# A change to a kernel

A Trainium2 kernel in Tile. Each change is traced through the code before it is run; then its result is given, and at the end why.

## The inputs

From the reference program:

~~~python
D_MODEL = 1024
BATCH = 1
SEQ = 512
DEPTH = 1
GRID_W = 64
HEAD_DIM = 64
A_HEADS = D_MODEL // (2 * HEAD_DIM)
A_KV_HEADS = A_HEADS // 4
A_WINDOW = 128
A_BLOCK = 128
B_HEADS = D_MODEL // (2 * HEAD_DIM)
B_KH_MAX = 8
B_KW = 16
D_FF = 4 * D_MODEL
EPS = 1e-6
A_WIDTH = A_HEADS * HEAD_DIM
A_KV_WIDTH = A_KV_HEADS * HEAD_DIM
B_WIDTH = B_HEADS * HEAD_DIM
IN_WIDTH = A_WIDTH + 2 * A_KV_WIDTH + 3 * B_WIDTH + 2 * D_MODEL
DEPTH_2 = 2
N_Q_HEADS = 8
N_KV_HEADS = 2
GQA_GROUP = N_Q_HEADS // N_KV_HEADS
ATTN_WIDTH = N_Q_HEADS * HEAD_DIM
KV_WIDTH = N_KV_HEADS * HEAD_DIM
N_CONV_GROUPS = 8
CONV_WIDTH = N_CONV_GROUPS * HEAD_DIM
MIX_WIDTH = ATTN_WIDTH + CONV_WIDTH
CONV_K = 3
WINDOW = 128
BLOCK = 128
D_FF_2 = 2816
NORM_EPS = 1e-6
Q_END = ATTN_WIDTH
K_END = Q_END + KV_WIDTH
V_END = K_END + KV_WIDTH
CB_END = V_END + CONV_WIDTH
CC_END = CB_END + CONV_WIDTH
CH_END = CC_END + CONV_WIDTH
IN_WIDTH_2 = CH_END
_drawn_inputs = setup_inputs
def setup_inputs(seed=0):
    out = dict(first_inputs(seed))
    for name, value in second_inputs(seed + 1).items():
        if name != "x":
            out[name + "_2"] = value
    return out
def setup_inputs(seed=0):
    import zlib
    import numpy as np
    out = dict(_drawn_inputs(seed))
    spreads = {}
    factors = {'norm_mix': 5.75,
     'b_gate': 21.407,
     'sink': 8.0,
     'rpb': 4.143,
     'attn_sink_2': 3.43,
     'norm_mlp': 6.297}
    for name, (base, spread) in spreads.items():
        noise = np.random.default_rng([zlib.crc32(name.encode()), seed]).standard_normal(out[name].shape)
        drawn = base * np.exp(spread * noise) if base else spread * noise
        out[name] = __import__('jax').numpy.asarray(drawn.astype(out[name].dtype))
    for name, factor in factors.items():
        out[name] = (out[name] * factor).astype(out[name].dtype)
    return out
~~~

## The kernel

This version passes the check below. Parts that the changes do not touch are left out, as marked.

~~~python
from contextlib import ExitStack
import numpy as np
import concourse.bass as bass
import concourse.tile as tile
from concourse import mybir
from concourse._compat import with_exitstack
F32 = mybir.dt.float32
F32R = mybir.dt.float32r
AF = mybir.ActivationFunctionType
ALU = mybir.AluOpType
PSUM = bass.MemoryType.PSUM
P = 128
S = 512
H = S // 2
D = 1024
KC = D // P
HD = 64
EPS = 1e-6
BIG = 1.0e30
QS = HD ** -0.5
UNIT = 1024
RAW_BUFS = 5
RING = 7
AHEAD = 5
LAG1, LAG2 = 1, 2
MID = 0.5
SLACK = (0.3, 0.2)
STEP = 2
WAIT = (1, 0)
NORM = {"mlp": (8, 10), (0, "ffn1"): (6, 8), (0, "ffn2"): (7, 10), (1, "ffn1"): (7, 10), (1, "ffn2"): (7, 10)}
PLAIN = {"mlp": 1, (0, "ffn1"): 2, (0, "ffn2"): 1, (1, "ffn1"): 1, (1, "ffn2"): 1}
ORDER = [0, 1, 4, 2, 5, 3, 6, 7]
VEC_NAMES = [("norm_mix", 0), ("norm_mlp", 0), ("norm_final", None),
             ("ffn1_norm_2", 0), ("ffn1_norm_2", 1), ("mix_norm_2", 0), ("mix_norm_2", 1),
             ("ffn2_norm_2", 0), ("ffn2_norm_2", 1), ("final_norm_2", None)]
VEC = {v: i for i, v in enumerate(VEC_NAMES)}
V_BG = 8 * len(VEC_NAMES)
V_CV = V_BG + 16
V_N = V_CV + 24
PRODUCTS = (1, 2, 6, 7, 5, 4, 3)
MIX1_HEAD = [("qa", 0), ("ka",), ("va",)]
FILL_AB = [("qa", 1), ("qa", 3), ("ga", 0), ("ga", 1), ("qa", 2), ("ga", 2), ("vb", 0), ("ga", 3), ("ga", 4),
# ... lines 43 to 45 left out
GB_ORDER = []
# ... lines 47 to 50 left out
FILL_C = [("q", 1), ("cc", 0), ("ch", 0), ("q", 2), ("cb", 0), ("cc", 1), ("ch", 1), ("q", 3), ("cc", 3),
          ("cb", 1), ("cc", 2), ("ch", 2), ("cb", 2), ("ch", 3), ("cb", 3)]
def cut(sizes):
    ends = np.cumsum(sizes)
    return [list(range(e - n, e)) for e, n in zip(ends, sizes)]
SLICES1 = cut([4, 4, 6, 6, 6, 6])
SLICES2 = cut([4, 6, 5, 7])
def ffn_order(name, slices, pairs):
    steps = []
    first = pairs(slices[0])
    plain = min(PLAIN[name], len(first) - 1)
    todo = [("R", p, j) for p in first[:plain] for j in range(4)]
    todo += [("P", p, k) for p in first[plain:] for k in PRODUCTS]
    for i, step in enumerate(todo):
        steps += [("norm", h) for h in range(2) if NORM[name][h] == i] + [step]
    for s in range(1, len(slices)):
        ps = pairs(slices[s])
        atoms = [("D", s - 1, n, part) for n in range(KC) for part in range(2)]
        wait = WAIT[slices is SLICES2] if s == 1 else 0
        places, done = 3 * len(ps) - wait, 0
        for i, p in enumerate(ps):
            for j, group in enumerate(((1, 2), (6, 7), (5, 4))):
                steps += [("P", p, k) for k in group]
                upto = len(atoms) * max(0, 3 * i + j + 1 - wait) // places
                steps += atoms[done:upto]
                done = upto
            steps.append(("P", p, 3))
    s = len(slices) - 1
    steps += [("D", s, n, 0) for n in ORDER[:2]]
    for i in range(KC):
        steps += [("D", s, ORDER[i], 1)] + [("D", s, n, 0) for n in ORDER[i + 2:i + 3]]
    return steps
def pairs1(ms):
    return [ms[i] for i in range(0, len(ms), 2)]
def pairs2(ms):
    return list(ms)
def _two_heads(base, c):
    a = np.arange(HD)
    return np.concatenate([base + HD * c + a, base + HD * (c + 4) + a])
def _block(base, c):
    return base + P * c + np.arange(P)
# ... lines 92 to 96 left out
    def tile_(key, arr, layer, r, c, parts=(0, 1)):
        blocks[key] = (arr, layer, r, [c])
        items.extend((key, p) for p in parts)
    for key in MIX1_HEAD + FILL_AB + GB_ORDER:
# ... lines 101 to 110 left out
    def ffn(name, slices, pairs, ups, down, layer):
        for step in ffn_order(name, slices, pairs):
            if step[0] in ("P", "R"):
                key = (name,) + step[:2]
                blocks[key] = (None, layer, rows, ups(step[1]))
                items.append((key, step[2]))
            elif step[0] == "D":
                key = (name, "D", step[1], step[2])
                blocks[key] = (down, layer, np.concatenate([_block(0, k) for k in slices[step[1]]]), [_block(0, step[2])])
                items.append((key, step[3]))
# ... lines 121 to 134 left out
    for key, _ in items:
        if key in where:
            continue
        arr, layer, r, cols = blocks[key]
# ... lines 139 to 151 left out
def pair_unit(unit, blocks):
    return unit[0][0] in ("w_up", "ffn1_wg_2", "ffn1_wu_2", "ffn2_wg_2", "ffn2_wu_2")
def dist_a():
    d = np.abs(np.arange(P)[:, None] + P - np.arange(3 * P)[None, :]).astype(np.float32)
    return np.where(d <= 128, d, BIG).astype(np.float32)
def dist_c():
    d = np.arange(P)[:, None] + P - np.arange(2 * P)[None, :]
    return np.where((d >= 0) & (d < 128), d, BIG).astype(np.float32)
def mask_b():
    out = np.zeros((P, 2, 48), np.float32)
    for v, i in enumerate((0, 3)):
        c = np.arange(16) + 16 * i
        start = np.clip(c - 8, 0, 48)
        ca = np.arange(48) + 16 * (i - 1)
        ok = (ca[None] >= start[:, None]) & (ca[None] < start[:, None] + 16)
        out[:, v] = np.repeat(np.where(ok, 0.0, -BIG).astype(np.float32), 8, axis=0)
    return out.reshape(P, 2 * 48)
@with_exitstack
def two_blocks(ctx, tc, plan, xT, wstream, vecs, sinks, rpb_g, dists, masks, outT):
    nc = tc.nc
    items, blocks, units, where = plan
    cst = ctx.enter_context(tc.tile_pool(name="cst", bufs=1))
    slot_p = ctx.enter_context(tc.tile_pool(name="slot", bufs=1))
    raw_p = ctx.enter_context(tc.tile_pool(name="raw", bufs=RAW_BUFS))
    wt_p = ctx.enter_context(tc.tile_pool(name="wt", bufs=RING))
    ft_p = ctx.enter_context(tc.tile_pool(name="ft", bufs=5))
    at_p = ctx.enter_context(tc.tile_pool(name="at", bufs=3))
    sm_p = ctx.enter_context(tc.tile_pool(name="sm", bufs=3))
    acc_p = ctx.enter_context(tc.tile_pool(name="acc", bufs=3, space=PSUM))
    y_p = ctx.enter_context(tc.tile_pool(name="yp", bufs=1, space=PSUM))
    sp_p = ctx.enter_context(tc.tile_pool(name="sp", bufs=2, space=PSUM))
    ctx.enter_context(tc.manual_schedule())
    xt = cst.tile([P, KC, S], F32, name="xt")
    x = [xt[:, n, :] for n in range(KC)]
    whole, slot = [None] * 52, [None] * 52
    def use_slot(i, dtype):
        whole[i] = slot_p.tile([P, S if i < 50 else 768], dtype, tag=f"r{i}", name=f"r{i}")
        slot[i] = whole[i][:, :S]
        return slot[i]
    for i in range(52):
        use_slot(i, F32R)
    inv = cst.tile([P, S], F32, name="inv")
    inv2 = cst.tile([P, S], F32, name="inv2")
    vec = cst.tile([P, V_N], F32, name="vec")
    ident = cst.tile([P, P], F32, name="ident")
    ones = cst.tile([P, P], F32, name="ones")
    onec = cst.tile([P, 1], F32, name="onec")
    dummy = cst.tile([P, 1], F32, name="dummy")
    epst = cst.tile([P, 1], F32, name="epst")
    dst = cst.tile([P, 640], F32, name="dst")
    msk = cst.tile([P, 2, 48, 1], F32, name="msk")
    snk = cst.tile([P, 3, 8], F32, name="snk")
    nsnk = cst.tile([P, 3, 8], F32, name="nsnk")
    hbg = cst.tile([P, 16], F32, name="hbg")
    gfg = cst.tile([P, KC], F32, name="gfg")
    sqa = inv
    free = list(range(16, 52))
    plain = set()
    def take(n, late=False):
        ids = [i for i in free if i >= 28] if late else list(free)
        got = ids[:n]
        assert len(got) == n, "no free slot"
        for i in got:
            free.remove(i)
        return got
    def give(ids):
        for i in ids:
            if i in plain:
                plain.remove(i)
                use_slot(i, F32R)
        free.extend(ids)
        free.sort()
    def as_f32(i):
        plain.add(i)
        return use_slot(i, F32)
    def pair_of(ids):
        return slot[ids[0]], slot[ids[1]]
    xh = [slot[2 * n] for n in range(KC)]
# ... lines 230 to 234 left out
        lo, hi = slice(0, H), slice(H, S)
# ... lines 236 to 240 left out
    raw, ready, live, sums_of, uses, combined = {}, {}, set(), {}, {}, set()
    for key, _ in items:
        for u, _ in where[key]:
            uses[u] = uses.get(u, 0) + 1
    def load_unit():
        u = st["unit"]
        if u >= len(units):
            return
        st["unit"] += 1
        w = sum(len(b[2]) for b in units[u])
        r = raw_p.tile([P, UNIT], F32, tag="raw", name=f"raw{u}")
        src = wstream[st["off"]: st["off"] + P * w].rearrange("(p f) -> p f", p=P)
        st["off"] += P * w
        nc.sync.dma_start(r[:, :w], src)
        raw[u] = r
    def parts_of(key, part):
        nk = len(blocks[key][2]) // P
        h = nk // 2
        return (0, h) if part == 0 else (h, nk)
# ... lines 260 to 263 left out
        key, part = items[idx]
# ... lines 265 to 273 left out
    def split_item(idx):
        key, part = items[idx]
        combine(idx)
        h = wt_p.tile([P, S], F32R, tag="wh", name=f"wh{idx}")
        lo = wt_p.tile([P, S], F32R, tag="wl", name=f"wl{idx}")
# ... lines 279 to 295 left out
        ready[idx] = (h, lo)
        for u, _ in where[key]:
# ... lines 298 to 307 left out
    def split_to(idx):
        oldest = min(live) if live else st["next"]
        idx = min(idx, oldest + RING - 1, len(items) - 1)
        while st["split"] <= idx:
            split_item(st["split"])
            st["split"] += 1
    def item(key, part, ahead=None):
        idx = st["next"]
        assert items[idx] == (key, part), (items[idx], (key, part))
        live.add(idx)
        split_to(idx + (AHEAD if ahead is None else ahead))
        st["next"] += 1
        return idx
    def done(idx):
        live.discard(idx)
        ready.pop(idx)
    class hid_of:
        def __init__(self, hid, ms):
            self.hid, self.ms = hid, ms
        def __len__(self):
            return len(self.ms)
        def __getitem__(self, k):
            return pair_of(self.hid[self.ms[k]])
    class Tile:
        def __init__(self, key, opnd, pool=None):
            self.key, self.opnd, self.n, self.got = key, opnd, 0, {}
            self.left = [b - a for a, b in (parts_of(key, 0), parts_of(key, 1))]
            pool, tag = pool or (acc_p, "acc")
            name = "_".join(str(k) for k in key).replace("(", "").replace(")", "")
            self.ps = bank(name) if tag == "sp" else pool.tile([P, S], F32, tag=tag, name=name)
        def fetch(self, part):
            self.got[part] = item(self.key, part)
        def mm(self, order):
            for kc in order:
                part = 0 if kc < parts_of(self.key, 0)[1] else 1
                for p in range(part + 1):
                    if p not in self.got:
                        self.fetch(p)
                h, lo = ready[self.got[part]]
                k0, k1 = parts_of(self.key, part)
                c = slice((kc - k0) * P, (kc - k0) * P + P)
                hx, lx = self.opnd[kc]
                self.n += 1
                end = self.n == len(self.opnd)
                nc.tensor.matmul(self.ps, h[:, c], hx, start=(self.n == 1), stop=False)
                nc.tensor.matmul(self.ps, h[:, c], lx, start=False, stop=False)
                nc.tensor.matmul(self.ps, lo[:, c], hx, start=False, stop=end)
                self.left[part] -= 1
                if self.left[part] == 0:
                    done(self.got[part])
        def mm_part(self, part):
            k0, k1 = parts_of(self.key, part)
            self.mm(range(k0, k1))
    deferred, evacs, spaced = [], [], []
    def flush():
        todo, deferred[:] = deferred[:], []
        for f in todo:
            f()
    def evacuate():
        todo, evacs[:] = evacs[:], []
        for _, f in todo:
            f()
    def linear(key, opnd, evac, pool=None, before=None):
        t = Tile(key, opnd, pool)
        t.mm(range(len(opnd)))
        flush()
        if before:
            before()
        evac(t.ps)
    def halves(key, opnd, evac):
        held = {}
        n = len(opnd)
        def step(k):
            def f():
                if k == 0:
                    held["t"] = Tile(key, opnd)
                held["t"].mm(range(k, min(k + STEP, n)))
                if k + STEP >= n:
                    flush()
                    evacuate()
                    evacs.append((key, lambda: evac(held["t"].ps)))
            return f
        return [step(k) for k in range(0, n, STEP)]
    def linear2(keys, opnd, evs, order, late, after=None):
        n_e = len(order) - late
        t0 = Tile(keys[0], opnd)
# ... lines 394 to 418 left out
    def ft(name):
        return ft_p.tile([P, S], F32, tag="ft", name=name)
    def big(tag, name):
        return at_p.tile([P, 768], F32, tag=tag, name=name)
    def split_act(src, hi, lo):
        nc.scalar.copy(hi, src)
        nc.vector.tensor_tensor(lo, src, hi.bitcast(F32), ALU.subtract)
    def bank(name, wide=False):
        t = sp_p.tile([P, 1024], F32, tag="sp", name=name)
        return t if wide else t[:, :512]
    def bank_y(name):
        return y_p.tile([P, 512], F32, tag="y", name=name)
    sums, xg = {}, {}
    sq_slots, late_sums = [], []
    def square_slot():
        sq_slots.extend(take(1, late=True))
        return as_f32(sq_slots[-1])
    def squares(n, acc, key, scale=None, adder=None, apart=KC, alone=False):
        own = ORDER.index(n) >= apart
        sq = square_slot() if own else acc if n == 0 else ft(f"sq{key}{n}")
        if scale is None:
            nc.scalar.activation(sq, x[n], AF.Square)
        else:
            nc.scalar.activation(sq, x[n], AF.Square, scale=scale)
        held = sq_slots[-1:] if own else []
        def total():
            sums[key] = [acc]
            if n:
                (adder or nc.vector).tensor_tensor(acc, acc, sq, ALU.add)
            for i in held:
                sq_slots.remove(i)
                give([i])
        def add():
            if own and alone:
                sums.setdefault(key, []).append(sq)
            elif own:
                late_sums.append(total)
            else:
                total()
        return add
    def prep(n, gcols, adder=None):
        g = gcols[:, n:n + 1]
        nc.scalar.activation(xh[n], x[n], AF.Copy, scale=g)
        add = squares(n, sqa, "a", adder=adder)
        nc.vector.scalar_tensor_tensor(xl[n], x[n], g, xh[n].bitcast(F32), ALU.mult, ALU.subtract)
        add()
    def prep_last(n, gcols):
        add = squares(n, sqa, "a", apart=7, alone=True)
        nc.scalar.activation(x[n], x[n], AF.Copy, scale=gcols[:, n:n + 1])
        add()
    def prep_pairs(n, gcols, second=None):
        g = gcols[:, n:n + 1]
        s = xs[n % 4]["slots"]
        lo, hi = slice(0, H), slice(H, S)
        def square():
            return squares(n, sqa, "a", None if second is None else second[:, n:n + 1], apart=4)
        if n < 4:
            t = big("bias", f"xg{n}")
            d = t[:, 2 * H:]
            xg[n] = t[:, :S]
            nc.scalar.activation(s[0][:, lo], x[n][:, lo], AF.Copy, scale=g)
            nc.vector.tensor_tensor(d, x[n][:, hi], x[n][:, lo], ALU.subtract)
            nc.scalar.activation(s[0][:, hi], d, AF.Copy, scale=g)
            nc.vector.scalar_tensor_tensor(s[1][:, lo], x[n][:, lo], g, s[0][:, lo].bitcast(F32), ALU.mult, ALU.subtract)
            nc.scalar.activation(t[:, lo], d, AF.Copy, scale=g)
            nc.scalar.activation(t[:, hi], x[n][:, hi], AF.Copy, scale=g)
            add = square()
            nc.vector.scalar_tensor_tensor(s[1][:, hi], d, g, s[0][:, hi].bitcast(F32), ALU.mult, ALU.subtract)
        else:
            t = ft(f"t23_{n}")
            u = ft(f"t4_{n}")
            nc.scalar.activation(s[2], x[n], AF.Copy, scale=g)
            nc.vector.scalar_tensor_tensor(t.rearrange("p (a q) -> p a q", a=2), x[n][:, None, hi].to_broadcast([P, 2, H]), g,
                                           xg.pop(n - 4).rearrange("p (a q) -> p a q", a=2), ALU.mult, ALU.subtract)
            nc.scalar.copy(s[4], t)
            nc.vector.scalar_tensor_tensor(u[:, lo], x[n][:, lo], g, t[:, lo], ALU.mult, ALU.subtract)
            nc.vector.scalar_tensor_tensor(s[3], x[n], g, s[2].bitcast(F32), ALU.mult, ALU.subtract)
            nc.scalar.copy(s[6][:, lo], u[:, lo])
            nc.vector.tensor_tensor(s[5], t, s[4].bitcast(F32), ALU.subtract)
            add = square()
            nc.vector.tensor_tensor(s[6][:, hi], u[:, lo], s[6][:, lo].bitcast(F32), ALU.subtract)
        add()
        if second is not None:
            if n == 0:
                xg["f"] = square_slot()
            squares(n, xg["f"], "f", apart=4)()
    def var_of(vp, *keys):
        for m, key in enumerate(keys):
            two = sums.pop(key)
            for i in range(4):
                for j, acc in enumerate(two):
                    nc.tensor.matmul(vp[:, 4 * m + i:4 * m + i + 1], acc[:, P * i:P * i + P], onec,
                                     start=(j == 0), stop=(j == len(two) - 1))
        assert not late_sums
        give(sq_slots)
        sq_slots.clear()
        return vp
    def diagonal(v4):
        dg = ft("dg")
        nc.vector.tensor_tensor(dg.rearrange("p (i t) -> p i t", i=4), ident[:, None, :].to_broadcast([P, 4, P]),
                                v4[:, :, None].to_broadcast([P, 4, P]), ALU.mult)
        return dg
    def spread(dg, sp):
        nc.tensor.matmul(sp, ones, dg, start=True, stop=True)
        return sp
    def make_inv(new_bank=bank, copy=True):
        vp = var_of(new_bank("varp"), "a")
        v4 = sm_p.tile([P, 4], F32, tag="v4", name="v4")
        nc.scalar.activation(v4, vp[:, 0:4], AF.Sqrt, bias=epst)
        nc.vector.reciprocal(v4, v4)
        dg = diagonal(v4)
        def second():
            sp = spread(dg, new_bank("spread"))
            if copy:
                nc.scalar.copy(inv, sp)
            return sp
        return second
    def preload(func):
        nc.scalar.activation(dummy, epst, func)
    def vcols(key):
        o = 8 * VEC[key]
        return vec[:, o:o + 8]
    def make_attention(kind, q, k, v, y, bias_of, sink_idx, band):
        def keys(i):
            return [i + b for b in band if 0 <= i + b < 4]
        state = {}
        def qk(s):
            c, i = divmod(s, 4)
            ks = keys(i)
            n = P * len(ks)
            sp = bank(f"s{kind}{s}", True).rearrange("p (g k) -> p g k", g=2)
            qh, ql = q(c)
            kh, kl = k(c)
            w = max(n, 2 * P)
            sl = slice(P * ks[0], P * ks[0] + w)
            for g in range(2):
                r = slice(HD * g, HD * g + HD)
                qs = slice(P * i, P * i + P)
                for j, (a, b) in enumerate(((qh, kh), (qh, kl), (ql, kh))):
                    nc.tensor.matmul(sp[:, g, :w], a[r, qs], b[r, sl], start=(j == 0), stop=(j == 2))
            bt = bias_of(c, i)
            t = big("t", f"t{kind}{s}").rearrange("p (g k) -> p g k", g=2)
            mx = sm_p.tile([P, 8], F32, tag="mx", name=f"mx{kind}{s}")
# ... lines 562 to 574 left out
        def soft(s):
# ... lines 576 to 578 left out
            den = sm_p.tile([P, 4], F32, tag="den", name=f"den{kind}{s}")
# ... lines 580 to 582 left out
            def rest():
                if sink_idx is not None:
                    nc.vector.tensor_tensor(den[:, 0:2], den[:, 0:2], mx[:, 6:8], ALU.add)
                nc.vector.reciprocal(den[:, 2:4], den[:, 0:2])
                for g in range(2):
                    nc.vector.tensor_scalar(t[:, g, :n], t[:, g, :n], den[:, 2 + g:3 + g], None, ALU.mult)
            return rest
        def tr(s):
            t, mx, n, ks = state[s]
            pp = bank(f"pt{kind}{s}", True)
            pv = pp.rearrange("p (j g q) -> p j g q", g=2, q=P)
            for j in range(len(ks)):
                for g in range(2):
                    nc.tensor.transpose(pv[:, j, g, :], t[:, g, P * j:P * j + P], ident)
            w = 256 * len(ks)
            ids = take(2, late=True) if len(band) == 2 else [50, 51]
            split_act(pp[:, :w], whole[ids[0]][:, :w], whole[ids[1]][:, :w])
            state[s] = ks, ids
# ... lines 601 to 620 left out
        return qk, soft, tr, pv_
    def run_attention(steps, fillers, needs, head=1, late=False):
        n = len(steps)
        lag = LAG2 if late else LAG1
        slots = n + lag + 1
        hold = [] if late else [50, 51]
        assert all(i in free for i in hold)
# ... lines 628 to 631 left out
        def fill():
            if not parts:
                key, c, make = queue.pop(0)
                fs = make()
                parts.extend((key if i == len(fs) - 1 else None, c / len(fs), f) for i, f in enumerate(fs))
            key, c, f = parts.pop(0)
            cost[0] += c
            f()
            have.add(key)
        def fill_to(share, slack):
            while (queue or parts) and cost[0] < total * share - slack:
                fill()
        for _ in range(2 * head):
# ... lines 645 to 669 left out
        give(hold)
    def scaled(ps, name, scale=1.0):
        t = ft(name)
        if scale == 1.0:
            nc.vector.tensor_tensor(t, ps, inv, ALU.mult)
        else:
            nc.vector.scalar_tensor_tensor(t, ps, scale, inv, ALU.mult, ALU.mult)
        return t
    def scaled_by_columns(ps, name, scale=1.0):
        t = ft(name)
        nc.vector.scalar_tensor_tensor(
            t.rearrange("p (c r) -> p r c", r=8), ps.rearrange("p (r c) -> p r c", r=8), scale,
            inv.rearrange("p (r c) -> p r c", r=8), ALU.mult, ALU.mult)
        return t
    def ev_split(ids, scale=1.0, turn=scaled):
        def f(ps):
            split_act(turn(ps, "evs", scale), slot[ids[0]], slot[ids[1]])
        return f
    def ev_v(ids, turn=scaled):
        def f(ps):
            t = turn(ps, "evv")
            def to_tokens():
                vp = bank("vtr")
                for j in range(4):
                    nc.tensor.transpose(vp[:, P * j:P * j + P], t[:, P * j:P * j + P], ident)
                split_act(vp, slot[ids[0]], slot[ids[1]])
            deferred.append(to_tokens)
        return f
    def y_plain(ids, frees, when_done=None):
        def f(c, ip, yp):
            if c not in ids:
                ids[c] = take(2, late=True)
            hi, lo = pair_of(ids[c])
            cs = slice(256 * ip, 256 * ip + 256)
            for g in range(2):
                r = slice(HD * g, HD * g + HD)
                src = yp[r, :, g, :]
                nc.scalar.copy(hi[r, cs].rearrange("p (a q) -> p a q", a=2), src)
                nc.vector.tensor_tensor(lo[r, cs].rearrange("p (a q) -> p a q", a=2), src,
                                        hi[r, cs].rearrange("p (a q) -> p a q", a=2).bitcast(F32), ALU.subtract)
            if ip == 1:
                give(frees(c))
                if c == 3 and when_done is not None:
                    when_done.append(True)
        return f
    def ev_res(n, scale, prepare):
        def f(ps):
            nc.vector.scalar_tensor_tensor(x[n], ps, scale, x[n], ALU.mult, ALU.add)
            if prepare:
                prepare(n)
        return f
# ... lines 721 to 728 left out
    for _ in range(RAW_BUFS - 2):
# ... lines 730 to 754 left out
    def ev_ga(n):
        def f(ps):
            nc.scalar.activation(mg[n], scaled(ps, "evg"), AF.Tanh, scale=0.5, bias=hbg[:, n:n + 1])
        return f
    def ev_pa(n):
        def f(ps):
            nc.vector.scalar_tensor_tensor(mg[n], mg[n], 1.0, ps, ALU.add, ALU.mult)
        return f
    gbt = {}
    def ev_gb(n):
        def f(ps):
            gbt[n] = t = scaled(ps, f"gb{n}")
            nc.scalar.activation(t, t, AF.Tanh, scale=0.5, bias=hbg[:, 8 + n:9 + n])
        return f
# ... lines 769 to 784 left out
    def alibi(kind, d0, w):
        def f(c, i):
            if (kind, c) not in bias_cache:
                bt = big("bias", f"al{kind}{c}").rearrange("p (g k) -> p g k", g=2)
                for g in range(2):
                    nc.vector.tensor_scalar(bt[:, g, :w], dst[:, d0:d0 + w], -(2.0 ** -(c + 4 * g + 1)), None, ALU.mult)
                bias_cache[(kind, c)] = bt
            bt = bias_cache[(kind, c)]
            return bt[:, :, P:] if i == 0 else bt
        return f
    def ids_pair(ids):
        return lambda c: pair_of(ids[c])
    def rpb_load(c, v):
        bt = big("bias", f"bb{c}{v}").rearrange("p (g k) -> p g k", g=2)
        nc.gpsimd.dma_start(bt, rpb_g[c, v % 2].rearrange("p (g n) -> p g n", g=2))
        bias_cache[(c, v)] = bt
# ... lines 801 to 805 left out
        lo, hi = (P, 384) if i == 0 else (0, 256) if i == 3 else (0, 384)
# ... lines 807 to 820 left out
    def needs_ab(s):
        c = s % 16 // 4
        if s < 16:
            return [("qa", c)] if c else []
        return [("qb", c), ("kb", c), ("vb", c)]
# ... lines 826 to 828 left out
    give([i for c in range(4) for i in ya[c]])
    mo = [take(2, late=True) for _ in range(KC)]
    def ev_pb(n):
        def f(ps):
            t = gbt.pop(n)
            nc.vector.scalar_tensor_tensor(
                t.rearrange("p (r c) -> p r c", r=8), t.rearrange("p (r c) -> p r c", r=8), 1.0,
                ps.rearrange("p (c r) -> p r c", r=8), ALU.add, ALU.mult)
            nc.vector.tensor_tensor(t, mg[n], t, ALU.add)
            nc.gpsimd.dma_start(x[n], xv[:, n, :])
            split_act(t, slot[mo[n][0]], slot[mo[n][1]])
        return f
    for key in GB_ORDER:
# ... lines 842 to 845 left out
    give([i for c in range(4) for i in yb[c]])
    LAST_POOL = {ORDER[-2]: (y_p, "y"), ORDER[-1]: (sp_p, "sp")}
    def out_linear(prefix, op, order, scale, prepare, before):
        linear2([prefix + ("wo", n) for n in ORDER[:2]], op, [ev_res(n, scale, prepare) for n in ORDER[:2]], order, 1)
        for n in ORDER[2:]:
            linear(prefix + ("wo", n), op, ev_res(n, scale, prepare), LAST_POOL.get(n), before if n == ORDER[-1] else None)
        preload(AF.Sqrt)
    A_OF = {1: "b11", 2: "b21", 6: "t2", 7: "t3", 5: "t1", 4: "t4", 3: "b22"}
    def feed_forward(name, slices, pairs, start, finish, scale, prepare):
        held, tiles, hid = {"plain": []}, {}, {}
        norm, later = {}, []
        lo, hi = slice(0, H), slice(H, S)
        def product(m, p):
            key = (name, "P", m)
            if p == 1:
                held[m] = {"X": acc_p.tile([P, S], F32, tag="acc", name=f"X{m}"), "g": ft(f"g{m}"), "u": ft(f"u{m}")}
# ... lines 862 to 867 left out
            for k in range(4):
# ... lines 869 to 874 left out
                nc.tensor.matmul(out, l[:, c], hx, start=False, stop=(k == 3), skip_group_check=skip)
            done(idx)
            g, u = d["g"], d["u"]
            if p == 1:
                nc.scalar.copy(g[:, lo], out)
            elif p == 2:
                nc.vector.tensor_tensor(g[:, lo], out, g[:, lo], ALU.add)
            elif p == 6:
                nc.scalar.copy(u[:, lo], out)
            elif p == 7:
                nc.scalar.copy(u[:, hi], out)
            elif p == 5:
                nc.scalar.copy(g[:, hi], out)
                nc.vector.tensor_tensor(u[:, hi], u[:, hi], g[:, hi], ALU.add)
            elif p == 4:
                nc.vector.tensor_tensor(u[:, lo], out, u[:, lo], ALU.add)
            else:
                later.extend(finish(m, g, u, out, hid))
                held.pop(m)
        def plain(m, j):
            key = (name, "R", m)
            if j == 0:
                held[m] = []
                for i in range(2):
                    ids = take(1, late=True)
                    held[m].append((acc_p.tile([P, S], F32, tag="acc", name=f"R{m}_{i}"), as_f32(ids[0]), ids))
                held["plain"].append(m)
            ps, t, _ = held[m][j % 2]
            idx = item(key, j, 0)
            h, l = ready[idx]
            for k in range(4):
                s = xs[k]["slots"][2 * (j // 2):]
                c = slice(P * k, P * k + P)
                first, skip = j < 2 and k == 0, j >= 2
                nc.tensor.matmul(ps, h[:, c], s[0], start=first, stop=False, skip_group_check=skip)
                nc.tensor.matmul(ps, h[:, c], s[1], start=False, stop=False, skip_group_check=skip)
                nc.tensor.matmul(ps, l[:, c], s[0], start=False, stop=(k == 3), skip_group_check=skip)
            done(idx)
            if j < 2:
                nc.scalar.copy(t[:, hi], ps[:, lo])
            else:
                nc.scalar.copy(t[:, lo], ps[:, lo])
                nc.vector.tensor_tensor(t[:, hi], ps[:, hi], t[:, hi], ALU.add)
        def plain_end(m):
            (_, t0, i0), (_, t1, i1) = held.pop(m)
            later.extend(finish(m, t0, t1, None, hid))
            later.append(lambda: give(i0 + i1))
        def down(s, n, part, before):
            assert not spaced
            last = s == len(slices) - 1
            while not set(slices[s] if part else slices[s][:len(slices[s]) // 2]) <= set(hid):
                later.pop(0)()
            if part == 0:
                pool = (LAST_POOL.get(n) if before else None) if last else None if n % 2 else (y_p, "y")
                tiles[n] = Tile((name, "D", s, n), hid_of(hid, slices[s]), pool)
            tiles[n].mm_part(part)
            if part == 1:
                if last and n == 0:
                    preload(AF.Sqrt)
                if last and n == KC - 1 and before:
                    before()
                ev_res(n, scale, prepare if last else None)(tiles.pop(n).ps)
                if n == KC - 1:
                    for m in slices[s]:
                        give(hid.pop(m))
        def first():
            plain(pairs(slices[0])[0], 0)
        def rest(before=None):
            for step in ffn_order(name, slices, pairs)[1:]:
                if step[0] == "P":
                    todo = later[:1]
                    del later[:1]
                    product(*step[1:])
                    for f in todo:
                        f()
                    split_to(st["next"] - 1 + AHEAD)
                    flush()
                    if spaced:
                        spaced.pop(0)()
                elif step[0] == "R":
                    plain(*step[1:])
                    for _ in range(-(-len(late_sums) // (4 - step[2]))) if len(late_sums) else ():
                        late_sums.pop(0)()
                    split_to(st["next"] - 1 + AHEAD)
                elif step[0] == "D":
                    down(*step[1:], before)
                    if later:
                        later.pop(0)()
                elif step[1] == 0:
                    norm["second"] = start()
                else:
                    norm["second"]()
                    for m in held["plain"]:
                        plain_end(m)
        return first, rest
    def finish_relu(m, g, u, c12, hid):
        lo, hi = slice(0, H), slice(H, S)
        if c12 is None:
            nc.vector.scalar_tensor_tensor(g, g, 0.0, inv, ALU.max, ALU.mult)
        else:
            nc.vector.scalar_tensor_tensor(g[:, hi], c12, 0.0, inv[:, hi], ALU.max, ALU.mult)
            nc.vector.scalar_tensor_tensor(g[:, lo], g[:, lo], 0.0, inv[:, lo], ALU.max, ALU.mult)
        nc.vector.scalar_tensor_tensor(u, u, 0.0, inv, ALU.max, ALU.mult)
        nc.scalar.activation(g, g, AF.Square)
        nc.scalar.activation(u, u, AF.Square)
        def split(k, t):
            hid[k] = take(2, late=True)
            split_act(t, *pair_of(hid[k]))
        return [lambda: split(m, g), lambda: split(m + 1, u)]
    def finish_silu(m, g, u, c12, hid):
        lo, hi = slice(0, H), slice(H, S)
        if c12 is None:
            nc.vector.tensor_tensor(g, g, inv, ALU.mult)
        else:
            nc.vector.tensor_tensor(g[:, hi], c12, inv[:, hi], ALU.mult)
            nc.vector.tensor_tensor(g[:, lo], g[:, lo], inv[:, lo], ALU.mult)
        nc.vector.tensor_tensor(u, u, inv, ALU.mult)
        def split():
            hid[m] = take(2, late=True)
            split_act(u, *pair_of(hid[m]))
        return [lambda: nc.scalar.activation(g, g, AF.Silu), lambda: nc.vector.tensor_tensor(u, u, g, ALU.mult), split]
    gf = vcols(("norm_final", None))
    def boundary_inv():
        vp = var_of(bank_y("varp"), "a", "f")
        v4 = sm_p.tile([P, 4], F32, tag="v4", name="v4")
        f4 = sm_p.tile([P, 4], F32, tag="f4", name="f4")
# ... lines 1001 to 1004 left out
        dg = diagonal(v4)
        nc.scalar.activation(f4, vp[:, 4:8], AF.Sqrt, bias=epst)
        def second():
            nc.scalar.copy(inv, spread(dg, bank_y("spread")))
            nc.vector.reciprocal(f4, f4)
            dg2 = diagonal(f4)
            def residual():
                invf = big("bias", "invf")[:, :S]
                nc.scalar.copy(invf, spread(dg2, bank_y("invf")))
                def times(n):
                    return lambda: nc.vector.scalar_tensor_tensor(x[n], x[n], gf[:, n:n + 1], invf, ALU.mult, ALU.mult)
                spaced.extend(times(n) for n in range(KC))
            deferred.append(residual)
        return second
    def mix2(l, before):
        qs, ys, tmp = {0: take(2)}, {}, {}
        ks, vs = take(2), take(2)
        linear2([(l,) + k for k in MIX2_HEAD], xop, [ev_split(qs[0], QS), ev_split(ks), ev_v(vs)], ar, 1, make_inv)
        cs = [take(2, late=True) for _ in range(4)]
        nc.vector.tensor_tensor(inv2, inv, inv, ALU.mult)
        def tap(j, c):
            o = V_CV + 12 * l + 4 * j + c
            return vec[:, o:o + 1]
        def ev_conv(kind, c):
            def f(ps):
                if kind == "cc":
                    tmp["cc", c] = u = ft("cc")
                    nc.vector.tensor_tensor(u, ps, inv2, ALU.mult)
                elif kind == "ch":
                    u = tmp.pop(("cc", c))
                    nc.vector.tensor_tensor(u, u, ps, ALU.mult)
                    tmp["y", c] = yv = ft("cy")
                    nc.scalar.activation(yv, u, AF.Copy, scale=tap(2, c))
                    nc.vector.scalar_tensor_tensor(yv[:, 1:], u[:, :S - 1], tap(1, c), yv[:, 1:], ALU.mult, ALU.add)
                    nc.vector.scalar_tensor_tensor(yv[:, 2:], u[:, :S - 2], tap(0, c), yv[:, 2:], ALU.mult, ALU.add)
                else:
                    b = scaled(ps, "cb")
                    nc.vector.tensor_tensor(b, b, tmp.pop(("y", c)), ALU.mult)
                    split_act(b, *pair_of(cs[c]))
            return f
        def fl(key):
            def make():
                if key[0] == "q":
                    qs[key[1]] = take(2)
                    return halves((l,) + key, xop, ev_split(qs[key[1]], QS))
                return halves((l,) + key, xop, ev_conv(*key))
            return (key, 1.0, make)
        f_c = make_attention(f"c{l}", ids_pair(qs), lambda c: pair_of(ks), lambda c: pair_of(vs),
                             y_plain(ys, lambda c: qs[c] + (ks + vs if c == 3 else [])),
                             alibi(f"c{l}", 384, 256), 1 + l, (-1, 0))
        run_attention([(*f_c, s) for s in range(16)], [fl(k) for k in FILL_C],
                      lambda s: [("q", s // 4)] if s >= 4 else [], late=True)
        both = [ys[c] for c in range(4)] + cs
        out_linear((l,), [pair_of(i) for i in both], [4, 5, 6, 7, 0, 1, 2, 3], 1.0,
                   lambda n: prep_pairs(n, vcols(("ffn2_norm_2", l))), before)
        for i in both:
            give(i)
    mlp = feed_forward("mlp", SLICES1, pairs1, lambda: make_inv(bank_y), finish_relu, 1.0,
                       lambda n: prep_pairs(n, gfg, gf))
    out_linear((), [pair_of(i) for i in mo], ar, 0.5, lambda n: prep_pairs(n, vcols(("norm_mlp", 0))), mlp[0])
    for i in mo:
        give(i)
    rest = mlp[1]
    for l in range(2):
        ffn1 = feed_forward((l, "ffn1"), SLICES2, pairs2, (lambda: make_inv(bank_y)) if l else boundary_inv, finish_silu,
                            0.5, lambda n: prep(n, vcols(("mix_norm_2", l))))
        ffn2 = feed_forward((l, "ffn2"), SLICES2, pairs2, lambda: make_inv(bank_y), finish_silu, 0.5,
                            (lambda n: prep_last(n, vcols(("final_norm_2", None)))) if l else
                            (lambda n: prep_pairs(n, vcols(("ffn1_norm_2", 1)))))
        rest(ffn1[0])
        ffn1[1]()
        mix2(l, ffn2[0])
        rest = ffn2[1]
    rest()
    last = make_inv(copy=False)()
    for n in range(KC):
        nc.vector.tensor_tensor(x[n], x[n], last, ALU.mult)
        (nc.sync if n % 2 else nc.scalar).dma_start(outT[P * n:P * n + P, :], x[n])
    assert st["next"] == len(items)
def kernel(**inputs):
    import concourse.bacc as _bacc
    from concourse.bass_utils import run_bass_kernel_spmd as _run
    inp = {k: np.asarray(v) for k, v in inputs.items()}
    plan = weight_plan()
    units = plan[2]
    stream = np.empty(sum(P * len(b[2]) for u in units for b in u), np.float32)
    off = 0
    for u in units:
        w = sum(len(b[2]) for b in u)
        block = stream[off:off + P * w].reshape(P, w)
        off += P * w
        o = 0
        for name, layer, rows, cols in u:
            n = len(rows)
            sub = inp[name][layer][rows][:, cols]
            block[:, o:o + n] = sub.reshape(n // P, P, P).transpose(1, 0, 2).reshape(P, n)
            o += n
    vecs = np.empty((P, V_N), np.float32)
    for (name, layer), i in VEC.items():
        v = inp[name] if layer is None else inp[name][layer]
        vecs[:, 8 * i:8 * i + 8] = v.reshape(8, P).T
    vecs[:, V_BG:V_BG + 16] = inp["b_gate"][0].reshape(16, P).T
    vecs[:, V_CV:] = inp["conv_w_2"].reshape(24, P).T
    sinks = np.stack([inp["sink"][0], inp["attn_sink_2"][0], inp["attn_sink_2"][1]])
    pad = np.full((8, 2, 15, 64), -BIG, np.float32)
    pad[:, 0, :, 16:47] = inp["rpb"][0]
    pad[:, 1, :, 23:39] = inp["rpb"][0][:, :, 7:23]
    rows = np.stack([pad[:, :, 7 - r:15 - r, :].transpose(0, 1, 3, 2).reshape(8, 2, 512) for r in range(8)], axis=2)
    rpb_g = np.stack([rows[..., 8 * (15 - c):8 * (15 - c) + 384] for c in range(16)], axis=2)
    rpb_g = rpb_g.reshape(4, 2, 2, P, 384).transpose(0, 2, 3, 1, 4).reshape(4, 2, P, 768)
    arrays = {
        "in_x": np.ascontiguousarray(inp["x"][0].T),
        "in_w": stream,
        "in_vec": vecs,
        "in_sink": np.ascontiguousarray(sinks),
        "in_rpb": np.ascontiguousarray(rpb_g),
        "in_dist": np.concatenate([dist_a(), dist_c()], axis=1),
        "in_mask": mask_b(),
    }
    nc = _bacc.Bacc("TRN2", target_bir_lowering=False, num_devices=1)
    args = [nc.dram_tensor(n, a.shape, mybir.dt.from_np(a.dtype), kind="ExternalInput").ap() for n, a in arrays.items()]
    out = nc.dram_tensor("out", (D, S), F32, kind="ExternalOutput").ap()
    with tile.TileContext(nc) as tc:
        two_blocks(tc, plan, *args, out)
    r = _run(nc, [arrays], core_ids=[0])
    return np.ascontiguousarray(r.results[0]["out"].T)[None]
~~~

## The check

Each version is built for the chip and then run in the instruction-level simulator with its race detector on. The run must end, and the outputs must be finite and agree with the reference within bounds. A version can fail by a data race, a semaphore race, a deadlock, NaN or inf, wrong values, a read of memory that it has not written, or a refusal by the build. The simulator fills memory that was never written with NaN and refuses most reads of bytes that still belong to an earlier tile. Tile gives a tile its slot at its first write; tiles of one tag take their slots in the order in which the code first writes them, while other ready work may be reordered; a deadlock over slots is found when the kernel is built.

## Change 1, to the kernel above

~~~diff
--- before.py
+++ after.py
@@ -30,6 +30,7 @@
 NORM = {"mlp": (8, 10), (0, "ffn1"): (6, 8), (0, "ffn2"): (7, 10), (1, "ffn1"): (7, 10), (1, "ffn2"): (7, 10)}
 PLAIN = {"mlp": 1, (0, "ffn1"): 2, (0, "ffn2"): 1, (1, "ffn1"): 1, (1, "ffn2"): 1}
 ORDER = [0, 1, 4, 2, 5, 3, 6, 7]
+LAST, HALVED = (1, "ffn2"), 4
 VEC_NAMES = [("norm_mix", 0), ("norm_mlp", 0), ("norm_final", None),
              ("ffn1_norm_2", 0), ("ffn1_norm_2", 1), ("mix_norm_2", 0), ("mix_norm_2", 1),
              ("ffn2_norm_2", 0), ("ffn2_norm_2", 1), ("final_norm_2", None)]
@@ -77,9 +78,10 @@
             steps.append(("P", p, 3))
     s = len(slices) - 1
     steps += [("D", s, n, 0) for n in ORDER[:2]]
-    for i in range(KC):
-        steps += [("D", s, ORDER[i], 1)] + [("D", s, n, 0) for n in ORDER[i + 2:i + 3]]
-    return steps
+    turns = [(("D", s, ORDER[i], 1), [("D", s, n, 0) for n in ORDER[i + 2:i + 3]]) for i in range(KC)]
+    for i, (end, begin) in enumerate(turns):
+        steps += begin if name == LAST and i >= KC - HALVED else [end] + begin
+    return steps + ([end for end, _ in turns[KC - HALVED:]] if name == LAST else [])
 def pairs1(ms):
     return [ms[i] for i in range(0, len(ms), 2)]
 def pairs2(ms):
@@ -330,7 +332,7 @@
             return pair_of(self.hid[self.ms[k]])
     class Tile:
         def __init__(self, key, opnd, pool=None):
-            self.key, self.opnd, self.n, self.got = key, opnd, 0, {}
+            self.key, self.opnd, self.n, self.got, self.end_at = key, opnd, 0, {}, None
             self.left = [b - a for a, b in (parts_of(key, 0), parts_of(key, 1))]
             pool, tag = pool or (acc_p, "acc")
             name = "_".join(str(k) for k in key).replace("(", "").replace(")", "")
@@ -348,7 +350,7 @@
                 c = slice((kc - k0) * P, (kc - k0) * P + P)
                 hx, lx = self.opnd[kc]
                 self.n += 1
-                end = self.n == len(self.opnd)
+                end = self.n == (self.end_at or len(self.opnd))
                 nc.tensor.matmul(self.ps, h[:, c], hx, start=(self.n == 1), stop=False)
                 nc.tensor.matmul(self.ps, h[:, c], lx, start=False, stop=False)
                 nc.tensor.matmul(self.ps, lo[:, c], hx, start=False, stop=end)
@@ -358,6 +360,20 @@
         def mm_part(self, part):
             k0, k1 = parts_of(self.key, part)
             self.mm(range(k0, k1))
+        def mm_tokens(self, part, cols):
+            if part not in self.got:
+                self.fetch(part)
+            h, lo = ready[self.got[part]]
+            k0, k1 = parts_of(self.key, part)
+            for kc in range(k0, k1):
+                c = slice((kc - k0) * P, (kc - k0) * P + P)
+                hx, lx = self.opnd[kc]
+                ps = self.ps[:, cols]
+                nc.tensor.matmul(ps, h[:, c], hx[:, cols], start=False, stop=False, skip_group_check=True)
+                nc.tensor.matmul(ps, h[:, c], lx[:, cols], start=False, stop=False, skip_group_check=True)
+                nc.tensor.matmul(ps, lo[:, c], hx[:, cols], start=False, stop=(kc == k1 - 1), skip_group_check=True)
+        def end(self, part):
+            done(self.got[part])
     deferred, evacs, spaced = [], [], []
     def flush():
         todo, deferred[:] = deferred[:], []
@@ -463,7 +479,7 @@
         nc.vector.scalar_tensor_tensor(xl[n], x[n], g, xh[n].bitcast(F32), ALU.mult, ALU.subtract)
         add()
     def prep_last(n, gcols):
-        add = squares(n, sqa, "a", apart=7, alone=True)
+        add = squares(n, sqa, "a")
         nc.scalar.activation(x[n], x[n], AF.Copy, scale=gcols[:, n:n + 1])
         add()
     def prep_pairs(n, gcols, second=None):
@@ -521,7 +537,7 @@
     def spread(dg, sp):
         nc.tensor.matmul(sp, ones, dg, start=True, stop=True)
         return sp
-    def make_inv(new_bank=bank, copy=True):
+    def make_inv(new_bank=bank):
         vp = var_of(new_bank("varp"), "a")
         v4 = sm_p.tile([P, 4], F32, tag="v4", name="v4")
         nc.scalar.activation(v4, vp[:, 0:4], AF.Sqrt, bias=epst)
@@ -529,9 +545,7 @@
         dg = diagonal(v4)
         def second():
             sp = spread(dg, new_bank("spread"))
-            if copy:
-                nc.scalar.copy(inv, sp)
-            return sp
+            nc.scalar.copy(inv, sp)
         return second
     def preload(func):
         nc.scalar.activation(dummy, epst, func)
@@ -925,8 +939,17 @@
             while not set(slices[s] if part else slices[s][:len(slices[s]) // 2]) <= set(hid):
                 later.pop(0)()
             if part == 0:
-                pool = (LAST_POOL.get(n) if before else None) if last else None if n % 2 else (y_p, "y")
+                if last:
+                    pool = LAST_POOL.get(n) if before else (y_p, "y") if n == 6 else None
+                else:
+                    pool = None if n % 2 else (y_p, "y")
                 tiles[n] = Tile((name, "D", s, n), hid_of(hid, slices[s]), pool)
+                if last and name == LAST and n in ORDER[KC - HALVED:]:
+                    tiles[n].end_at = parts_of(tiles[n].key, 0)[1]
+            if last and name == LAST and part == 1 and n in ORDER[KC - HALVED:]:
+                if n == ORDER[-1]:
+                    finale(tiles)
+                return
             tiles[n].mm_part(part)
             if part == 1:
                 if last and n == 0:
@@ -937,6 +960,55 @@
                 if n == KC - 1:
                     for m in slices[s]:
                         give(hid.pop(m))
+        def finale(tiles):
+            gcols = vcols(("final_norm_2", None))
+            ends = ORDER[KC - HALVED:]
+            own = take(1, late=True)
+            sq_end = as_f32(own[0])
+            roots = {}
+            def output(n, cols):
+                tiles[n].mm_tokens(1, cols)
+                nc.vector.scalar_tensor_tensor(x[n][:, cols], tiles[n].ps[:, cols], scale, x[n][:, cols], ALU.mult, ALU.add)
+                sq = sq_end if n == ends[-1] else ft(f"sqe{n}")
+                nc.scalar.activation(sq[:, cols], x[n][:, cols], AF.Square)
+                nc.scalar.activation(x[n][:, cols], x[n][:, cols], AF.Copy, scale=gcols[:, n:n + 1])
+                if n != ends[-1]:
+                    nc.vector.tensor_tensor(sqa[:, cols], sqa[:, cols], sq[:, cols], ALU.add)
+            def root(h):
+                vp = bank(f"varp{h}")
+                for i in range(2):
+                    t = slice(H * h + P * i, H * h + P * i + P)
+                    for j, acc in enumerate((sqa, sq_end)):
+                        nc.tensor.matmul(vp[:, i:i + 1], acc[:, t], onec, start=(j == 0), stop=(j == 1))
+                v2 = sm_p.tile([P, 4], F32, tag="v4", name="v2")[:, :2]
+                nc.scalar.activation(v2, vp[:, 0:2], AF.Sqrt, bias=epst)
+                nc.vector.reciprocal(v2, v2)
+                dg = ft("dg")[:, :H]
+                nc.vector.tensor_tensor(dg.rearrange("p (i t) -> p i t", i=2), ident[:, None, :].to_broadcast([P, 2, P]),
+                                        v2[:, :, None].to_broadcast([P, 2, P]), ALU.mult)
+                roots[h] = dg
+            def stores(h, sp, ns):
+                cols = slice(H * h, H * h + H)
+                for n in ns:
+                    nc.vector.tensor_tensor(x[n][:, cols], x[n][:, cols], sp, ALU.mult)
+                    (nc.sync if n % 2 else nc.scalar).dma_start(outT[P * n:P * n + P, cols], x[n][:, cols])
+            lo, hi = slice(0, H), slice(H, S)
+            for n in ends:
+                output(n, lo)
+            for n in ends[:2]:
+                output(n, hi)
+            root(0)
+            output(ends[2], hi)
+            sp = spread(roots[0], bank("spread0")[:, :H])
+            stores(0, sp, range(3))
+            output(ends[3], hi)
+            stores(0, sp, range(3, KC))
+            root(1)
+            sp = spread(roots[1], bank("spread1")[:, :H])
+            stores(1, sp, range(KC))
+            give(own)
+            for n in ends:
+                tiles.pop(n).end(1)
         def first():
             plain(pairs(slices[0])[0], 0)
         def rest(before=None):
@@ -1076,10 +1148,6 @@
         mix2(l, ffn2[0])
         rest = ffn2[1]
     rest()
-    last = make_inv(copy=False)()
-    for n in range(KC):
-        nc.vector.tensor_tensor(x[n], x[n], last, ALU.mult)
-        (nc.sync if n % 2 else nc.scalar).dma_start(outT[P * n:P * n + P, :], x[n])
     assert st["next"] == len(items)
 def kernel(**inputs):
     import concourse.bacc as _bacc
~~~

### Trace

**1. Hunks in order.**
- `LAST, HALVED = (1, "ffn2"), 4`: constants.
- `ffn_order`: the last slice's part-1 steps of four outputs move to the end for `LAST`.
- `Tile.__init__`/`mm`: `end_at` moves the `stop` flag.
- `mm_tokens`, `end`: part 1 over a column range, on the same bank; the weight item is released separately.
- `prep_last`: `apart=7, alone=True` goes.
- `make_inv`: `copy` and the return value go.
- `down`: last-slice pool choice (tags `acc`, `y`), `end_at`, early return into `finale`.
- `finale`: a `slot` tile, `ft`, `v4` and `sp` tiles, `x`, `sqa`, `outT`.
- The old tail is removed.

**2. Step order.** With `ORDER = [0,1,4,2,5,3,6,7]` and `KC - HALVED = 4`, the list for `LAST` is D0.0, D1.0; D0.1, D4.0; D1.1, D2.0; D4.1, D5.0; D2.1, D3.0; then only `begin`: D6.0, D7.0, nothing, nothing; then D5.1, D3.1, D6.1, D7.1. For other names `steps += [end] + begin` equals the old loop. The plan's items come from the same `ffn_order(name, ...)`. In `finale` the first loop `for n in ends: output(n, lo)` with ends [5,3,6,7] fetches part 1 of 5, 3, 6, 7, which meets `assert items[idx] == (key, part)`. Every item is fetched, so `st["next"] == len(items)` holds.

**3. Weight ring.** Can four held items choke `RING = 7`? They are the last four indices L-4..L-1. `split_to` caps at `oldest + RING - 1` and at `len(items) - 1`, so all four fit. A slot reused by index i belongs to i-7, already `done`. The second call of `mm_tokens` finds `part in self.got` and `ready` still filled; `end(1)` pops it once, after the last use. Part 0 is released by `self.left[0]` in `mm`.

**4. Raw units.** A D key of the last slice has 7*128 = 896 columns, so two do not fit in `UNIT = 1024`. D5, D3, D6 and D7 now hold raw tiles together: 4 of `RAW_BUFS = 5`. How many units are loaded ahead is partly in omitted lines (`split_item`, and those after `for _ in range(RAW_BUFS - 2)`); no fault can be read from what is printed.

**5. PSUM slots.** `rest()` for `LAST` has `before` None, so output 6 goes to `y` and the rest to `acc`. First writes in `acc`: 0, 1, 4 (0 evacuated), 2 (1 evacuated), 5 (4 evacuated), 3 (2 evacuated), 7. At D7.0 the live `acc` tiles are 5, 3, 7: three of three. `y` was last held by the earlier slice's D6, whose atoms all precede the last-slice list. The choice also affects `ffn1[1]()`, which has no `before`: output 6 takes `y` there and is evacuated at its own part 1 before `mix2`. Banks are unchanged: 3 + 1 + 2*2 = 8.

**6. Accumulation bits.** The last slice has 7 blocks, so parts are (0,3) and (3,7). `end_at` is 3: the third block's last matmul carries `stop`. Block 1 wrote all 512 columns with `start=(self.n == 1)`, so the bits of the whole bank are set. `mm_tokens` uses `start=False`, columns 0:256 then 256:512, and so adds; the Trainium skill's page on PSUM says a matmul without the first flag accumulates where the bit is set. No other tile shares these banks, so no other `start` clears them. Resuming after `stop` passes `skip_group_check=True`, as `plain` does at j >= 2.

**7. Bank conflict?** `output(5, hi)` has TensorE write the bank from which VectorE read the low half. Both are accesses of one tile, and Tile orders same-bank accesses of two engines within a tensor. The added wait is short, since three other outputs lie between the two halves of output 5.

**8. Sums of squares.** For 0, 1, 4, 2 `prep_last` runs `squares(n, sqa, "a")` with `apart=KC`, so `own` is false; n = 0 writes `sqa` whole, the others add at once. `sqa = inv`: is `inv` still needed? Part 1 of output 0 loops `later.pop(0)()` until `hid` has every member, and `finish_silu` multiplies by `inv` before it returns those closures, so all readers precede. In `output`, 5, 3, 6 add into `sqa[:, cols]` and 7 leaves its square in `sq_end[:, cols]`. Each total has all eight terms exactly once. Square reads `x` before the in-place gain Copy, both on ScalarE and tied by the tracked write-after-read.

**9. Root before its inputs?** `root(0)` reads `sqa` and `sq_end` at tokens 0:256; all four low outputs precede it. `root(1)` reads 256:512; the high outputs are 5, 3 before `root(0)`, then 6, then 7, all before `root(1)`. The high half of `sq_end` is unwritten during `root(0)`, but `acc[:, t]` stops at 256. Inside `root` the i = 1 start clears bits of column 0, already complete; data stays. `vp[:, 0:2]` has both columns written.

**10. Shapes.** `v2` is [P,2], written by Sqrt, then inverted; `dg` is [P,256] viewed as 2x128, built from `ident` and `v2` broadcast; `spread` multiplies `ones` by it into [P,256]. The stored operand is `x[n][:, cols]` [P,256] times `sp`; one PSUM input with one SBUF input is legal on VectorE. Destination `outT[P * n:..., cols]` is [128,256]. Both halves times eight n cover the output.

**11. Rotating tiles.** `sp` has two slots: varp0, spread0, varp1, spread1. varp1 needs varp0's reader, the Sqrt of `root(0)`; spread1 needs spread0's readers, and `stores(0, sp, range(3, KC))` stands before `root(1)`. `ft` has five slots: `roots[0]` survives one further `ft` (output 6 high). A new `sqe` tile is made per call and only its written columns are read. No cycle: PE's `spread` waits only on instructions issued earlier.

**12. Slot for `sq_end`.** Late slots number 24 (28..51); the last slice's `hid` holds 14 and the earlier slice was given back at its output 7. `take(1, late=True)` finds one. `as_f32` makes a fresh F32 tile whose low and high halves are written by output 7. The early return skips `give(hid.pop(m))`, but nothing takes slots afterwards.

**13. Stores in time.** `stores(0, sp, range(3))` uses 0, 1, 2, all finished with their gain before the finale. The rest use 3 to 7, whose low halves are done. Low stores and high updates touch disjoint columns of `xt`; a DMA reads `x` after the tracked VectorE write.

**14. Removed code.** The only call with `copy=False` left with the tail; printed callers discard the inner result. What `linear2` does with it is left out. `sums["a"]` stays unpopped, harmlessly, and `late_sums` stays empty.

**15. Forecast.** No fault was found. The riskiest new access is the half-bank accumulation after `stop`, closed by `start=(self.n == 1)` over the full bank plus `start=False` afterwards. Remaining doubt lies in the unseen raw-unit prefetch depth. The version is expected to pass.

Verdict before the run: it passes the check (chance of passing: 86 in 100).

### Result

The version passed the check. It also gave the right result on a Trainium2 chip.

## Why change 1 passed

A near version deadlocked:

~~~text
DeadlockException: Deadlock detected!
Tile 1, 'ffn2'_D_3_7_26845 (needed by I-26846, InstMatmult from kernel.py::354) is waiting for a slot of tag 'acc' of pool 'acc' (bufs=3); all of that tag's slots are held by 1, 'ffn2'_D_3_3_26817, 1, 'ffn2'_D_3_5_26782, 1, 'ffn2'_D_3_6_26831.
If the tiles on a line above must be live at the same time, raise bufs= for their tag or give some of them another tag.
  line 1189, in kernel: with tile.TileContext(nc) as tc:
~~~

From that version to this one (the hunks that bear on the fault; 7 others are left out):

~~~diff
--- before.py
+++ after.py
@@ -939,6 +940,11 @@
                 later.pop(0)()
             if part == 0:
-                pool = (LAST_POOL.get(n) if before else None) if last else None if n % 2 else (y_p, "y")
+                if last:
+                    pool = LAST_POOL.get(n) if before else (y_p, "y") if n == 6 else None
+                else:
+                    pool = None if n % 2 else (y_p, "y")
                 tiles[n] = Tile((name, "D", s, n), hid_of(hid, slices[s]), pool)
+                if last and name == LAST and n in ORDER[KC - HALVED:]:
+                    tiles[n].end_at = parts_of(tiles[n].key, 0)[1]
             if last and name == LAST and part == 1 and n in ORDER[KC - HALVED:]:
                 if n == ORDER[-1]:
~~~

The easiest place to break is the PSUM slot count. For `LAST`, the part-1 steps of outputs 5, 3, 6 and 7 move behind every part-0 step, and `finale` finishes them. Four accumulators are therefore open at once, while the `acc` pool has `bufs=3`.

The line that keeps this right is `pool = LAST_POOL.get(n) if before else (y_p, "y") if n == 6 else None`. Output 6 takes the `y` bank, last used by the earlier slice's output 6, so 5, 3 and 7 fill `acc` exactly.

In the near version the last slice had `(LAST_POOL.get(n) if before else None) if last`. With no `before` in the final `rest()`, all four went to `acc`. Its message says so: tile `D_3_7`, needed by I-26846, waits for tag `acc`, whose slots are held by `D_3_3`, `D_3_5` and `D_3_6`. Those are released only after their part-1 matmuls, which the code issues after output 7's first write. Nothing can free a slot.

The rule, that a tile needs a free slot of its tag at its first write, comes from the message and the check's statement. The message pins the pool choice. The other differing lines are not named by it, and no run shows the pool line changed alone (not run).

The trace in hindsight. Step 5 decided it: it counted 5, 3 and 7 as three of three `acc` slots, with output 6 in `y`, and the near version, which put output 6 in `acc` as well, deadlocked with four accumulators for those three slots. Step 15 instead names the half-bank accumulation after `stop` as the riskiest access; step 6 had closed that. The passing check settles for the simulator the raw-unit doubt of step 4, which rested on left-out lines, and the discarded return value in `linear2` of step 14, also left out. The separate chip run gave the right result too.

To carry over. When a reordering postpones the last part of several accumulations, list every accumulator open at the latest first write and count them per tag against `bufs`, with the pool that the code really picks for each.
